# A change to a kernel

A Trainium2 kernel in Tile. Each change is traced through the code before it is run; then its result is given, and at the end why.

## The inputs

From the reference program:

~~~python
D_MODEL = 1024
BATCH = 1
SEQ = 256
DEPTH = 2
MLA_HEADS = 8
MLA_Q_RANK = 512
MLA_KV_RANK = 256
MLA_NOPE = 128
MLA_ROPE = 64
MLA_V = 128
ROPE_THETA = 10000.0
Q_BLOCK = 128
NSA_HEADS = 16
NSA_GROUPS = 4
NSA_DK = 96
NSA_DV = 64
CMP_LEN = 32
CMP_STRIDE = 16
SEL_BLOCK = 64
SEL_TOPN = 16
WINDOW = 512
NSA_Q_BLOCK = 64
N_BRANCH = 3
FORCE = 1e6
REL_BUCKETS = 32
REL_MAX_DIST = 128
D_FF = 2816
N_EXPERTS = 8
TOP_K = 2
D_FF_EXPERT = 3584
MOE_BLOCK = 256
LN_EPS = 1e-5
RMS_EPS = 1e-6
kernel_name = 'hybrid_mla_nsa_deepnorm_moe'
~~~

The reference program's inputs, by name, type and shape:

~~~text
x: float32 [1, 256, 1024]
mla_w_in: float32 [1, 1024, 832]
mla_q_norm: float32 [1, 512]
mla_w_q_up: float32 [1, 512, 1536]
mla_kv_norm: float32 [1, 256]
mla_w_kv_up: float32 [1, 256, 2048]
mla_w_out: float32 [1, 1024, 1024]
nsa_w_in: float32 [1, 1024, 3504]
nsa_cmp_pe_k: float32 [1, 32, 96]
nsa_cmp_w1_k: float32 [1, 32, 96, 96]
nsa_cmp_w2_k: float32 [1, 96, 96]
nsa_cmp_pe_v: float32 [1, 32, 64]
nsa_cmp_w1_v: float32 [1, 32, 64, 64]
nsa_cmp_w2_v: float32 [1, 64, 64]
nsa_w_out: float32 [1, 1024, 1024]
rel_bias: float32 [32, 16]
ffn_w_gate: float32 [1, 1024, 2816]
ffn_w_up: float32 [1, 1024, 2816]
ffn_w_down: float32 [1, 2816, 1024]
moe_w_router: float32 [1, 1024, 8]
moe_w_gate: float32 [1, 8, 1024, 3584]
moe_w_up: float32 [1, 8, 1024, 3584]
moe_w_down: float32 [1, 8, 3584, 1024]
ln_mix_g: float32 [2, 1024]
ln_mix_b: float32 [2, 1024]
ln_ffn_g: float32 [2, 1024]
ln_ffn_b: float32 [2, 1024]
~~~

## The kernel

This version passes the check below. Parts that the changes do not touch are left out, as marked.

~~~python
import math
from collections import deque
from contextlib import ExitStack
import concourse.bass as bass
import concourse.tile as tile
from concourse import mybir
F32 = mybir.dt.float32
F32R = mybir.dt.float32r
I32 = mybir.dt.int32
AF = mybir.ActivationFunctionType
ALU = mybir.AluOpType
AX = mybir.AxisListType
D = 1024
# ... lines 14 to 17 left out
E = 8
FE = 3584
FF = 2816
NJ = FE // 512
def body(tc, a, out, tap=None, upto=9):
# ... lines 23 to 25 left out
    ctx.enter_context(tc.manual_schedule(engines={mybir.EngineType.PE}))
    man = ctx.enter_context(ExitStack())
    man.enter_context(tc.manual_schedule(engines={mybir.EngineType.DVE, mybir.EngineType.Activation, mybir.EngineType.Pool}))
    cp = ctx.enter_context(tc.tile_pool(name="const", bufs=1))
    st = ctx.enter_context(tc.tile_pool(name="stream", bufs=1))
    xp = ctx.enter_context(tc.tile_pool(name="xs", bufs=1))
# ... lines 32 to 38 left out
    def f(ap):
        return ap.bitcast(F32)
# ... lines 41 to 51 left out
    def load(src, shape, where=None):
# ... lines 53 to 56 left out
        if where is None:
# ... lines 58 to 60 left out
        if isinstance(where, list):
# ... lines 62 to 69 left out
        if isinstance(src, list):
# ... lines 71 to 73 left out
        elif len(src.shape) == 4:
# ... lines 75 to 86 left out
    def split_half(raw, i, own=None, later=False, done=None, n_=None):
        r, n, (na, nb) = raw
        h = n // 2
        if own is not None:
            hi, lo = (z[:, i * 1024:(i + 1) * 1024] for z in own)
        else:
            if n_ is None:
# ... lines 94 to 97 left out
        act.copy(hi[:, :h], src)
        def rest():
            (pool if later == "pool" else dve).tensor_tensor(lo[:, :h], src, f(hi[:, :h]), op=ALU.subtract)
            if done:
                done()
        los.append(rest)
        if later is not True:
            flush()
        return tuple(t[:, :h].rearrange("p (a b) -> p a b", b=nb) for t in (hi, lo))
    def split(raw):
        na, nb = raw[2]
        parts = [split_half(raw, i) for i in range(2)]
        def w(k, c0=0, c1=None):
            return tuple(t[:, k % (na // 2), c0:nb if c1 is None else c1] for t in parts[k // (na // 2)])
# ... lines 112 to 114 left out
    class Chunk:
        def __init__(self, key, src, shape, uses, own, auto):
            self.key, self.src, self.shape, self.own, self.auto = key, src, shape, own, auto
            self.where, self.prev = None, []
            self.uses = [uses, uses]
            self.raw, self.parts, self.blocked = None, [None, None], own is not None
            self.whole = [False, False]
            self.plain = False
    plan, chunks, halves, ring, nload, last_in = [], {}, deque(), deque(), [0], {}
    places = {"raw": s_raw, "four": lambda: four()}
    for z in ("xna", "xnb", "lng", "xTh", "xTl"):
        places[z] = slot(xp, z)
    for z in ("s1", "s2", "x3Th", "x3Tl"):
        places[z] = lambda z=z: slot(ep, z)()
# ... lines 129 to 131 left out
    def add(key, src, shape, uses, own=None, auto=True, where="raw", plain=False):
        c = Chunk(key, src, shape, uses, own, auto)
        c.plain = plain
        for z in dict.fromkeys(where) if isinstance(where, list) else [where]:
            q = last_in.setdefault(z, [])
            m = {"raw": NR, "four": 99, "xe": 2}.get(z, 1)
            if len(q) >= m:
                c.prev.append(q[-m])
            q.append(c)
        c.where = [places[z] for z in where] if isinstance(where, list) else places[where]
        plan.append(c)
        chunks[key] = c
        if not plain:
            halves.extend([(c, 0), (c, 1)])
    def fetch(c):
        assert all(z.whole[1] for z in c.prev), c.key
        c.raw = load(c.src() if callable(c.src) else c.src, c.shape, c.where)
    def loads():
        while nload[0] < len(plan):
            c = plan[nload[0]]
            if c.auto:
                if not all(z.whole[1] for z in c.prev):
# ... lines 154 to 156 left out
    def pump(n=1, later=False):
        for _ in range(n):
# ... lines 159 to 161 left out
            if c.raw is None or c.blocked:
                return
            if c.own is None:
                if not free:
                    if ring[0][0].uses[ring[0][1]] > 0:
                        return
                    free.append(ring.popleft()[2])
                    if len(free) + len(ring) > ring_n[0]:
                        given.append(free.pop())
                        continue
                n_ = free.popleft()
                ring.append((c, i, n_))
            elif i == 0:
                c.own = c.own()
            halves.popleft()
            def done(c=c, i=i):
                c.whole[i] = True
                loads()
            c.parts[i] = split_half(c.raw, i, c.own, later, done, None if c.own else n_)
    def raw_of(*key):
        c = chunks[key]
        assert c.plain and c.raw is not None, key
        return [z.rearrange("p (a b) -> p a b", b=c.shape[1]) for z in c.raw[0]]
    def used(*key):
        chunks[key].uses, chunks[key].whole = [0, 0], [True, True]
        loads()
    def get(*key):
        c = chunks[key]
        na, nb = c.shape
        def w(k, c0=0, c1=None):
            i = k // (na // 2)
            while c.parts[i] is None:
                m = len(halves)
                pump()
                assert len(halves) < m, (key, k, halves[0][0].key, ring[0][0].key if ring else None)
            if not c.whole[i]:
                flush()
            c.uses[i] -= 1
            assert c.uses[i] >= 0, key
            return tuple(t[:, k % (na // 2), c0:nb if c1 is None else c1] for t in c.parts[i])
# ... lines 202 to 204 left out
    def mm3(o, l, r, first, last):
        lh, ll = l
        rh, rl = r
        pe.matmul(o, lh, rh, start=first, stop=False)
        pe.matmul(o, lh, rl, start=False, stop=False)
        pe.matmul(o, ll, rh, start=False, stop=last)
# ... lines 211 to 223 left out
    x0 = xp.tile([128, 2, D], F32, tag="xna", bufs=1, name="x0")
    for t in range(2):
        sp.dma_start(x0[:, t, :], a["x"][0, t * 128:(t + 1) * 128, :])
# ... lines 227 to 241 left out
    def own_m():
        return [ep.tile([128, 2048], F32R, tag=z, bufs=1, name=nm("wom")) for z in ("y", "s2")]
# ... lines 244 to 269 left out
    cols = [(k, c, c0 + 128 * c) for k, c0, n in cols for c in range(n)]
    for i in range(0, len(cols), 2):
        for j, (k, c, c0) in enumerate(cols[i:i + 2]):
            ctile[k, c] = i // 2, j
        add(("ct", i // 2), [wn[:, :, c0:c0 + 128] for _, _, c0 in cols[i:i + 2]], (16, 128), 8)
    if len(cols) % 2:
        c = plan[-1]
        c.uses[1], c.whole[1] = 0, True
        halves.pop()
    for kp in range(4):
# ... lines 280 to 285 stand in the diff
        k, e, j, i = key[:4]
        w = a[{"mg": "moe_w_gate", "mu": "moe_w_up", "md": "moe_w_down"}[k]][0]
        w = w[0] if e == 0 else w[bass.ds(order[e], 1)][0]
        if k == "md":
            if key[4:]:
                return w[j * 512:(j + 1) * 512, i * 512:(i + 1) * 512].rearrange("(k p) n -> p k n", p=128)
            r0 = j * 512 + i * 256
            return w[r0:r0 + 256, :].rearrange("(k p) n -> p k n", p=128)
        return w.rearrange("(k p) n -> p k n", p=128)[:, 4 * i:4 * i + 4, j * 512:(j + 1) * 512]
    def moe_keys():
        prev = None
        for e in range(E):
            for j in range(NJ):
                for k in ("mg", "mu"):
                    yield from ((k, e, j, i) for i in range(2))
                if prev:
                    yield from (("md", *prev, i) for i in range(2))
                prev = e, j
        yield from (("md", *prev, i, 1) for i in range(2))
    first = [["four"] * 2] * 4 + ["raw"] * 5 + ["s1", "xe", "xTh", "xTl", "xna", "xe", "s2", "x3Tl", ["whi", "wlo"]]
    then = ["raw"] * 5 + ["s1", "xTh", "xTl", "xna", "s2", "x3Tl", ["whi", "wlo"]]
    keys = list(moe_keys())
    seq = first + then * 4 + (then + ["x3Th"]) * 30
    for n, key in enumerate(keys):
        where = seq[n]
# ... lines 311 to 317 stand in the diff
    o_ = 0
    for k, n in CONST_COLS:
        off[k] = C[:, o_:o_ + n]
        o_ += n
    ident = off["ident"]
# ... lines 323 to 329 stand in the diff
    sin = off["sin"].rearrange("p (t n) -> p t n", t=2)
    nsin = off["nsin"].rearrange("p (t n) -> p t n", t=2)
    ones = cp.tile([128, 128], F32, name="ones")
    pool.memset(ones, 1.0)
    nhalf = cp.tile([128, 1], F32, name="nhalf")
    pool.memset(nhalf, -0.5)
    gq = cp.tile([128, 6], F32, name="gq")
    wrs = cp.tile([128, 8, 16], F32R, name="wrs")
    def bc_load(g, b, p=None, tag="lng"):
# ... lines 339 to 345 left out
    def evac2(hi, lo, src, hv=None):
        act.copy(hi, src)
        dve.tensor_tensor(lo, src, f(hi), op=ALU.subtract)
    def transpose_x(xn, xT, t, kk, bank=None):
        p = (bank or pT)()
        for i in range(4):
            k = 4 * kk + i
            pe.transpose(p[:, i * 128:(i + 1) * 128], xn[:, t, k * 128:(k + 1) * 128], ident)
        evac2(*(z[:, 4 * kk:4 * kk + 4, t * 128:(t + 1) * 128] for z in xT), p.rearrange("p (k n) -> p k n", k=4))
    def rpow(o, i):
        pool.tensor_tensor(o, i, nhalf.to_broadcast(list(i.shape)) if i.shape[-1] > 1 else nhalf, op=ALU.pow)
    H = [slice(0, 512), slice(512, 1024)]
# ... lines 358 to 361 left out
    def ln_square(sm, r, hf, scr):
        if hf == 0:
            dve.tensor_scalar(sm[:, 2:3], sm[:, 0:1], -2.0 / D, None, op0=ALU.mult)
        act.activation(scr, r[:, H[hf]], AF.Square, bias=sm[:, 2:3], accum_out=sm[:, 3 + hf:4 + hf])
    def ln_mean(sm):
        dve.tensor_scalar(sm[:, 5:6], sm[:, 0:1], sm[:, 1:2], -1.0 / D, op0=ALU.add, op1=ALU.mult)
        act.activation(sm[:, 6:7], sm[:, 5:6], AF.Square, bias=sm[:, 2:3], scale=-1.0)
    def ln_rstd(sm):
        dve.tensor_scalar(sm[:, 7:8], sm[:, 3:4], sm[:, 4:5], 1.0 / D, op0=ALU.add, op1=ALU.mult)
        dve.tensor_scalar(sm[:, 7:8], sm[:, 7:8], sm[:, 6:7], LN_EPS, op0=ALU.subtract, op1=ALU.add)
        rpow(sm[:, 8:9], sm[:, 7:8])
    def ln_gain(sm, r, z, g, hf):
        dve.scalar_tensor_tensor(z[:, H[hf]], r[:, H[hf]], sm[:, 5:6], g[:, H[hf]], op0=ALU.add, op1=ALU.mult)
    def ln_out(sm, z, b, hf):
        dve.scalar_tensor_tensor(z[:, H[hf]], z[:, H[hf]], sm[:, 8:9], b[:, H[hf]], op0=ALU.mult, op1=ALU.add)
    def ln_tile(xr, hsrc, xn, t, g, b):
        r = xn[:, t, :]
        sm = ln_sums()
        def s1():
            scr = ln_scr()
            for i, c in enumerate(H):
                dve.scalar_tensor_tensor(r[:, c], xr[:, t, c], ALPHA, hsrc[i], op0=ALU.mult, op1=ALU.add,
# ... lines 384 to 397 left out
    for kk in range(2):
        for t in range(2):
            transpose_x(x0, xT, t, kk, pT if kk else pA)
# ... lines 401 to 416 left out
    pe.transpose(p[:, :6], gn, ident[:6, :6])
    dve.tensor_copy(gq, p[:, :6])
    for j in (6, 0, 1, 2, 3, 4, 5):
        for k in (6, 7):
            latent(j, k)
        if j == 6:
            act.copy(krl, krp[:64, :256])
# ... lines 424 to 427 left out
        dve.scalar_tensor_tensor(lT[1][:, j, :], p, gq[:, j:j + 1], f(lT[0][:, j, :]), op0=ALU.mult, op1=ALU.subtract)
# ... lines 429 to 438 left out
    def q_rope(t):
# ... lines 440 to 442 left out
        pqr.append(p)
    def q_heads(c):
# ... lines 445 to 451 left out
        def put(p, h0):
            dve.tensor_tensor(qn[:, h0:h0 + 2, :], p.rearrange("p (i n) -> p i n", i=2),
                              rbc[:, 0, None, :].to_broadcast([128, 2, 256]), op=ALU.mult)
# ... lines 455 to 458 left out
    def rope_k():
# ... lines 460 to 462 left out
        dve.tensor_tensor(tm[:, :, 0, :], krv[:, :, 1, :], nsin, op=ALU.mult)
        dve.tensor_tensor(tm[:, :, 1, :], krv[:, :, 0, :], sin, op=ALU.mult)
        for t in range(2):
            dve.tensor_tensor(kc_[:, t], krv[:, t], cos[:, t, None, :].to_broadcast([128, 2, 32]), op=ALU.mult)
# ... lines 467 to 469 left out
    def rope_kT():
        p = pT()
        for t in range(2):
            pe.transpose(p[:, t * 128:(t + 1) * 128], kr2[:, t].rearrange("p c n -> p (c n)"), ident)
        act.copy(krT, p[:, :256])
    rt = {}
    def rope_q(t):
# ... lines 477 to 480 left out
        dve.tensor_tensor(t1.rearrange("p (h n) -> p h n", h=16), qr[:, t, :].rearrange("p (h n) -> p h n", h=16),
                          cos[:, t, None, :].to_broadcast([128, 16, 32]), op=ALU.mult)
        dve.tensor_tensor(t2v[:, :, 0, :], qv[:, :, 1, :], nsin[:, t, None, :].to_broadcast([128, 8, 32]), op=ALU.mult)
        dve.tensor_tensor(t2v[:, :, 1, :], qv[:, :, 0, :], sin[:, t, None, :].to_broadcast([128, 8, 32]), op=ALU.mult)
        dve.tensor_tensor(t1, t1, t2, op=ALU.add)
        rt[t] = t1
    def rope_qT(t):
        p = pT()
        for c in range(4):
            pe.transpose(p[:, c * 128:(c + 1) * 128], rt[t][:, c * 128:(c + 1) * 128], ident)
        act.copy(qrT[:, :, t * 128:(t + 1) * 128], p.rearrange("p (c n) -> p c n", c=4))
    def kv_heads(c):
        def keys(hp):
# ... lines 494 to 498 left out
            h0 = 4 * c + 2 * hp
            dve.tensor_tensor(kn[:, h0:h0 + 2, :], p.rearrange("p (i n) -> p i n", i=2),
                              rbc[:, 1, None, :].to_broadcast([128, 2, 256]), op=ALU.mult)
# ... lines 502 to 514 left out
    for q, (n, s2) in enumerate(((512.0, 192.0), (256.0, 1.0))):
        dve.tensor_scalar(rnat[:, q, :], psn[:, 2 * q:2 * q + 2], s2 / n, s2 * RMS_EPS, op0=ALU.mult, op1=ALU.add)
# ... lines 517 to 519 left out
    for t in range(2):
        pe.transpose(p[:, t * 64:(t + 1) * 64], krl[:, t * 128:(t + 1) * 128], ident[:64, :64])
    act.copy(kr, p[:, :128].rearrange("p (t n) -> p t n", t=2))
# ... lines 523 to 528 left out
    for q in range(2):
        for t in range(2):
            dve.tensor_scalar(dg[:, q, t, :], ident, rnat[:, q, t:t + 1], None, op0=ALU.mult)
# ... lines 532 to 537 left out
    act.copy(rbc, p.rearrange("p (q n) -> p q n", q=2))
    pq.append(go(1))
# ... lines 540 to 555 left out
    x1 = xp.tile([128, 2, D], F32, tag="xnb", bufs=1, name="x1")
    aS = {}
    BL = ((0, 0, 128), (1, 128, 256))
    def att_s(h0):
        ps = [pB(), pB()]
        for t, c0, nk in BL:
            for i, p in enumerate(ps):
                pe.matmul(p[:, c0:c0 + nk], qn[:, h0 + i, t * 128:t * 128 + 128], kn[:, h0 + i, :nk], start=True, stop=False)
            for i, p in enumerate(ps):
                c = slice(64 * i, 64 * i + 64)
                pe.matmul(p[:, c0:c0 + nk], qrT[c, h0 // 2, t * 128:t * 128 + 128], krT[c, :nk], start=False, stop=True)
        for i, p in enumerate(ps):
            sm_ = mp.tile([128, 384], F32, tag="s", bufs=3, name=nm("s"))
            nmx = mp.tile([128, 4], F32, tag="nmx", bufs=3, name=nm("nmx"))
            for t, c0, nk in BL:
                dve.tensor_tensor_reduce(sm_[:, c0:c0 + nk], p[:, c0:c0 + nk], trim[:, 256 - nk:], -1.0, 3e38,
                                         ALU.add, ALU.min, nmx[:, t:t + 1])
                act.activation(sm_[:, c0:c0 + nk], sm_[:, c0:c0 + nk], AF.Exp, bias=nmx[:, t:t + 1], scale=-1.0,
                               accum_out=nmx[:, 2 + t:3 + t])
            aS[h0 + i] = sm_, nmx
    def att_d(h):
# ... lines 577 to 579 left out
        for t, c0, nk in BL:
            dve.tensor_scalar(sm_[:, c0:c0 + nk], sm_[:, c0:c0 + nk], nmx[:, t:t + 1], None, op0=ALU.mult)
    def att_t(h):
        sm_, _ = aS.pop(h)
        p = pT()
        for b in range(3):
            pe.transpose(p[:, b * 128:(b + 1) * 128], sm_[:, b * 128:(b + 1) * 128], ident)
        pt_ = mp.tile([128, 384], F32, tag="pt", bufs=2, name=nm("ptT"))
        act.copy(pt_, p[:, :384])
# ... lines 589 to 595 left out
    def accum(acc, t, w, lhs, kp, nk, kks=(0, 1)):
        if acc[t] is None:
            acc[t] = [pA(), pA()]
        for kk in kks:
            k = 2 * kp + kk
            for hf in range(2):
                mm3(acc[t][hf], lhs(k, t * 128, t * 128 + 128), w(kk, hf * 512, hf * 512 + 512), k == 0, k == nk - 1)
    acc = [None, None]
    def cut(pair):
        return lambda k, c0, c1: (pair[0][:, k, c0:c1], pair[1][:, k, c0:c1])
    def wo(t, kp, kks=(0, 1)):
        accum(acc, t, get("mo", kp), cut(oT), kp, 8, kks)
# ... lines 608 to 633 left out
    fp = fl.enter_context(tc.tile_pool(name="ffn", bufs=1))
# ... lines 635 to 638 left out
    L = [ln_tile(x0, acc[t], x1, t, g_ln, b_ln) for t in range(2)]
# ... lines 640 to 644 left out
    transpose_x(x1, xT, 0, 0)
    transpose_x(x1, xT, 0, 1)
    wo(1, 3, (1,))
    if upto <= 1:
        now(L[1])
        if tap:
            tap("x1", x1)
# ... lines 652 to 663 left out
    def nat(q, i, t, ks=range(8)):
        if (i, t) not in pn:
            pn[i, t] = pB() if i == 0 else pA()
        c0 = 256 * (q == "u")
        for k in ks:
            mm3(pn[i, t][:, c0:c0 + 256], sl(xT, slice(None), k, slice(t * 128, t * 128 + 128)), get(q, i)(k),
                k == 0, k == 7)
    hn = {}
    def nat_h(i, t):
        p = pn.pop((i, t))
        sg = fp.tile([128, 256], F32, tag="sg", bufs=2, name=nm("sg"))
        hn[i, t] = fp.tile([128, 256], F32, tag="hh0", bufs=4, name=nm("hh"))
        act.activation(sg, p[:, :256], AF.Silu)
        dve.tensor_tensor(hn[i, t], sg, p[:, 256:], op=ALU.mult)
    def nat_T(i):
        hT = h_tiles()
# ... lines 680 to 710 left out
    def ffn_gu(i):
        hT = h_tiles()
# ... lines 713 to 718 left out
        for c in range(2):
            p = pp[c]
            sg = fp.tile([128, 256], F32, tag="sg", bufs=2, name=nm("sg"))
            hh = fp.tile([128, 256], F32, tag="hh", bufs=2, name=nm("hh"))
# ... lines 723 to 726 left out
    acc = [None, None]
# ... lines 728 to 772 left out
    tp = ctx.enter_context(tc.tile_pool(name="four", bufs=1))
    def four(dt=F32):
        return tp.tile([128, 1024], dt, tag="four", bufs=4, name=nm("four"))
# ... lines 776 to 789 left out
    def t_tile(key, c, p, ks=range(8)):
# ... lines 791 to 793 left out
    def heads_T(key, put, scale=None, eng=None):
# ... lines 795 to 840 left out
    ce = cl.enter_context(tc.tile_pool(name="cmp", bufs=1))
# ... lines 842 to 851 left out
    act.copy(wrs[:, :, 0:8], wr)
    dve.tensor_tensor(wrs[:, :, 8:16], wr, f(wrs[:, :, 0:8]), op=ALU.subtract)
# ... lines 854 to 859 left out
    pe.transpose(p[:96, :32], pe_n[:, :96], ident[:32, :32])
    pe.transpose(p[:64, 32:64], pe_n[:, 96:], ident[:32, :32])
    act.copy(pek, p[:96, :32])
    act.copy(pev, p[:64, 32:64])
    w1k = [four()[:96, :768].rearrange("p (l e) -> p l e", l=8) for _ in range(4)]
# ... lines 865 to 878 left out
    def cmp_x(srcT, pe_t, dd, nc_):
        nl_ = 32 // nc_
        X = ce.tile([128, nl_, 4, 15], F32, name=nm("X"))
        for c in range(nc_):
            for g in range(4):
                base = srcT[:, g, :]
                win = bass.AP(tensor=base.tensor, offset=base.offset + c, ap=[base.ap[0], [nc_, nl_], [16, 15]])
                dve.tensor_tensor(X[c * dd:(c + 1) * dd, :, g, :], win,
                                  pe_t[:, c::nc_, None].to_broadcast([dd, nl_, 15]), op=ALU.add)
        return X
    def cmp_hidden(X, w1, dd, nc_, dst):
        nl_ = 32 // nc_
        p = pT()
        for l in range(nl_):
            pe.matmul(p[:dd, :60], w1(l), X[:nc_ * dd, l].rearrange("p g n -> p (g n)"),
# ... lines 894 to 897 left out
        act.copy(h, p[:dd, :60])
        dve.tensor_tensor(u, h, h, op=ALU.mult)
        dve.tensor_scalar(u, u, 0.044715, 1.0, op0=ALU.mult, op1=ALU.add)
        dve.tensor_tensor(u, u, h, op=ALU.mult)
# ... lines 902 to 905 left out
        dve.tensor_tensor(dst, hv3, uv3, op=ALU.mult)
# ... lines 907 to 923 left out
    act.copy(kcmpT[:, :, :15], p[:96, :60].rearrange("p (g n) -> p g n", g=4))
    T = [four().rearrange("p (h n) -> p h n", h=4) for _ in range(4)]
# ... lines 926 to 929 left out
    def bias(g, h, j0, n, step=1):
        z = T[g] if h is None else T[g][:, h, :]
# ... lines 932 to 943 left out
    def cmp_s(g):
# ... lines 945 to 955 left out
        dve.tensor_reduce(m0, s8, axis=AX.X, op=ALU.max)
        dve.tensor_tensor(s8, s8, m0[:, :, None].to_broadcast([128, 8, 16]), op=ALU.subtract)
        act.activation(s8, s8, AF.Exp)
        cS[g] = s, m
    def cmp_d(g):
# ... lines 961 to 964 left out
        for t in range(2):
            dve.tensor_tensor(s[:, t], s[:, t], cmask[:, t, None, :].to_broadcast([128, 4, 16]), op=ALU.mult)
        dve.tensor_reduce(m0, s8, axis=AX.X, op=ALU.add)
        dve.scalar_tensor_tensor(m[:, 0], m[:, 0], 1e-30, igv[:, :, 4 * g:4 * g + 4, 0], op0=ALU.max, op1=ALU.mult)
        dve.reciprocal(m1, m0)
        dve.tensor_tensor(pc.rearrange("p t h n -> p (t h) n")[:, :, :16], s8,
                          m1[:, :, None].to_broadcast([128, 8, 16]), op=ALU.mult)
    def cmp_t(g):
        p = pT()
        for t in range(2):
            pe.transpose(p[:, t * 128:(t + 1) * 128], pc[:, t].rearrange("p h n -> p (h n)"), ident)
        aC[g] = lp.tile([128, 256], F32, tag="pcT", bufs=2, name=nm("pcT"))
        act.copy(aC[g], p[:, :256])
# ... lines 978 to 991 left out
    for i in range(4):
        act.copy(vcmp[32 * i:32 * i + 32, :, i, :], p[32 * i:32 * i + 32, :256].rearrange("p (g n) -> p g n", g=4))
# ... lines 994 to 1008 left out
    def nsa_d(g, i, t, sm):
        s, m = sm
        h, nk = 4 * g + i, 128 * (t + 1)
        dve.scalar_tensor_tensor(m[:, 0:2], m[:, 2:4], 1e-30, igv[:, t, h, 1:3], op0=ALU.max, op1=ALU.mult)
        dve.reciprocal(m[:, 2:4], m[:, 0:2])
        for b in range(2):
            c = slice(b * nk, (b + 1) * nk)
            dve.tensor_scalar(s[:, c], s[:, c], m[:, 2 + b:3 + b], None, op0=ALU.mult)
    def nsa_t(t, sm, eng):
# ... lines 1018 to 1020 left out
        for b in range(nb):
            pe.transpose(p[:, b * 128:(b + 1) * 128], s[:, b * 128:(b + 1) * 128], ident)
        sT = lp.tile([128, 512], F32, tag="sT", bufs=4, name=nm("sT"))
        (dve.tensor_copy if eng is dve else act.copy)(sT[:, :nb * 128], p[:, :nb * 128])
        return sT
    O, late = {}, []
    def nsa_v(g, i, t, sTs):
# ... lines 1028 to 1038 left out
        if i == 3:
            late.append((g, t))
# ... lines 1041 to 1047 left out
    for _ in range(2):
        x = xe_tile()
        oT.append(tuple(z.rearrange("p (c n) -> p c n", c=4) for z in (x[:, :1024], x[:, 1024:])))
    acc = [None, None]
    def wo(t, kp, kks=(0, 1)):
        accum(acc, t, get("no", kp), lambda k, c0, c1: tuple(z[:, k % 4, c0:c1] for z in oT[k // 4]), kp, 8, kks)
    steps = [(g, 2 * c + q, t) for g in range(4) for c in range(2) for t in range(2) for q in range(2)]
    aS, aT = {}, {}
    LS, LT = 2, 4
    NS = len(steps)
    auto[0] = False
    for n in range(NS + LT):
        if n < NS:
            g, i, t = steps[n]
            if n % 8 == 0:
                if g > 0:
                    qg = qn_
                if g < 3:
                    qn_, th = q_group(g + 1)
                    fq.extend(th)
                else:
                    chunks["no", 1].blocked = False
                    fq.extend([lambda t=t, kp=kp, kk=kk: wo(t, kp, (kk,)) for t, kp in ((0, 0), (0, 1), (0, 2))
                               for kk in range(2)])
            aS[n] = nsa_s(g, i, t, qg)
        if 0 <= n - 1 < NS:
            nsa_d(*steps[n - 1], aS[n - 1])
# ... lines 1075 to 1079 left out
        for x, off in zip(('a', 'b', 's', 'd', 't'), (7, 7, 7, 8, 9)):
            m = n - off + 8
# ... lines 1082 to 1088 left out
        if 0 <= n - LS < NS:
            aT[n - LS] = nsa_t(steps[n - LS][2], aS.pop(n - LS), dve if n in (1, 2, 4, 9, 10, 12, 17, 18, 20, 25, 26, 28, 33, 34, 36) else act)
        while late:
            nsa_o(*late.pop(0))
        if 0 <= n - LT < NS and (n - LT) % 2:
            nsa_v(*steps[n - LT], [aT.pop(n - LT - 1), aT.pop(n - LT)])
# ... lines 1095 to 1104 left out
    ep = el.enter_context(tc.tile_pool(name="moe", bufs=1))
# ... lines 1106 to 1125 left out
    x3T = (ep.tile([128, 8, 256], F32R, tag="x3Th", name="x3Th"), ep.tile([128, 8, 256], F32R, tag="x3Tl", name="x3Tl"))
    lg = ep.tile([128, 2, 8], F32, name="lg")
    lgT = ep.tile([16, 256], F32, name="lgT")
    two = ep.tile([16, 8], F32, name="two")
    dve.tensor_tensor(two, ident[:16, 0:8], ident[:16, 8:16], op=ALU.add)
    sel = ep.tile([128, 2, 8], F32, name="sel")
    choice = ep.tile([128, 6, 8], F32, name="choice")
    posm, coef = choice[:, 0:2], choice[:, 2:4]
    cs = ep.tile([128, 2, 2], F32, name="cs")
    cmp = ep.tile([128, 2, 128], F32, tag="hTp", bufs=1, name="cmp")
    cmp = [cmp[:, i].rearrange("p (t e f) -> p t e f", t=2, e=8) for i in range(2)]
    L = [ln_tile(x2, acc[t], x3, t, g_ln, b_ln) for t in range(2)]
# ... lines 1138 to 1160 left out
    def logits():
# ... lines 1162 to 1168 left out
        act.copy(lgT, q)
# ... lines 1170 to 1174 left out
    def choose():
        lj = lg[:, :, None, :].to_broadcast([128, 2, 8, 8])
        le = lg[:, :, :, None].to_broadcast([128, 2, 8, 8])
        c0, c1 = cmp
        dve.tensor_tensor(c0, lj, le, op=ALU.is_equal)
        dve.tensor_tensor(c0, c0, jlt[:, None].to_broadcast([128, 2, 8, 8]), op=ALU.mult)
        dve.tensor_tensor(c1, lj, le, op=ALU.is_gt)
        dve.tensor_tensor(c0, c0, c1, op=ALU.add)
        dve.tensor_reduce(sel, c0, axis=AX.X, op=ALU.add)
        dve.tensor_scalar(sel, sel, 1.5, None, op0=ALU.is_lt)
        dve.tensor_reduce(cs[:, 0], lg, axis=AX.X, op=ALU.max)
        dve.tensor_tensor(coef, lg, cs[:, 0, :, None].to_broadcast([128, 2, 8]), op=ALU.subtract)
        act.activation(coef, coef, AF.Exp)
    def weigh():
        dve.tensor_tensor(coef, coef, sel, op=ALU.mult)
        dve.tensor_reduce(cs[:, 0], coef, axis=AX.X, op=ALU.add)
        dve.reciprocal(cs[:, 1], cs[:, 0])
        dve.tensor_tensor(coef, coef, cs[:, 1, :, None].to_broadcast([128, 2, 8]), op=ALU.mult)
    def scale(t):
        act.activation(y[:, t, :], x3[:, t, :], AF.Copy, scale=ALPHA)
# ... lines 1195 to 1212 stand in the diff
        pe.matmul(p[:, 8:16], utri, sel[:, 1, :], start=True, stop=False)
        pe.matmul(p[:, 8:16], ones, sel[:, 0, :], start=False, stop=True)
        pe.matmul(p[:, 16:24], ones, sel[:, 0, :], start=True, stop=False)
        pe.matmul(p[:, 16:24], ones, sel[:, 1, :], start=False, stop=True)
# ... lines 1217 to 1225 stand in the diff
        w = four()
        key, rank = w[:, 0:8], w[:, 8:16]
        gt, at = (w[:, i:i + 64].rearrange("p (a b) -> p a b", a=8) for i in (64, 128))
        z = w[:, 256:640].rearrange("p (q a b) -> p q a b", q=6, a=8)
        dve.scalar_tensor_tensor(key, cnt, 8.0, tie, op0=ALU.mult, op1=ALU.add)
        dve.tensor_tensor(gt, key[:, None, :].to_broadcast([128, 8, 8]), key[:, :, None].to_broadcast([128, 8, 8]),
                          op=ALU.is_gt)
        dve.tensor_reduce(rank, gt, axis=AX.X, op=ALU.add)
        dve.tensor_tensor(at, rank[:, None, :].to_broadcast([128, 8, 8]),
                          turn[:, :, None].to_broadcast([128, 8, 8]), op=ALU.is_equal)
# ... lines 1236 to 1247 stand in the diff
            mm3(p, sl(x3T, slice(None), kk, slice(t * 128, t * 128 + 128)), w(k), kk == 0, kk == 7)
    def gather(e, base):
        G = {"n": None}
        def onehot():
            oh = ep.tile([128, 2, 128], F32R, tag="oh", bufs=2, name=nm("oh"))
            ohT = ep.tile([128, 2, 128], F32R, tag="ohT", bufs=2, name=nm("ohT"))
            slot_of = iota[:, base:base + 128]
            if base == 0:
                slot_of = ep.tile([128, 128], F32, tag="slot", bufs=1, name=nm("slot"))
                dve.scalar_tensor_tensor(slot_of, upper, fold[:, e:e + 1], iota[:, :128], op0=ALU.mult, op1=ALU.add)
            for t in range(2):
                dve.tensor_scalar(oh[:, t, :], slot_of, by[0][:, t, e:e + 1], None, op0=ALU.is_equal)
            G["oh"], G["ohT"] = oh, ohT
            x = ep.tile([128, 2048], F32R, tag="x3Th", bufs=1, name=nm("xe")) if (e, base) == (0, 0) else xe_tile()
            G["xe"] = x.rearrange("p (k n) -> p k n", k=8)
        S = {}
        def tokens(kk, i0):
# ... lines 1265 to 1267 left out
            for i in range(i0, i0 + 2):
                k = 4 * kk + i
                for t in range(2):
                    pe.matmul(p[:, i * 128:(i + 1) * 128], x3[:, t, k * 128:(k + 1) * 128], f(G["oh"][:, t, :]),
                              start=t == 0, stop=t == 1)
            if i0:
                evac2(*(G["xe"][:, 4 * kk:4 * kk + 4, q:q + 128] for q in (0, 128)), p.rearrange("p (k n) -> p k n", k=4))
        def onehot_T():
            p = pT()
            for t in range(2):
                pe.transpose(p[:, t * 128:(t + 1) * 128], f(G["oh"][:, t, :]), ident)
            act.copy(G["ohT"], p[:, :256].rearrange("p (t n) -> p t n", t=2))
        return G, [onehot] + [lambda kk=kk, i0=i0: tokens(kk, i0) for kk in range(2) for i0 in (0, 2)] + [onehot_T]
    def hid(pg, pu):
        sh = four()
        sg, hh = sh[:, :512], sh[:, 512:]
        act.activation(sg, pg, AF.Silu)
        dve.tensor_tensor(hh, sg, pu, op=ALU.mult)
# ... lines 1286 to 1315 stand in the diff
            for t in range(2):
# ... lines 1317 to 1323 stand in the diff
    def dense_u(t, kh):
        dense(pu[t], t, get("mu", 0, 0, kh), kh)
    hds = []
    def hidden(t):
        hh = hid(pg[t], pu[t])
        hd = four(F32R)
        hds.append((hd[:, :512], hd[:, 512:]))
        evac2(*hds[t], hh)
    if not tap:
# ... lines 1333 to 1347 left out
    y = ep.tile([128, 2, D], F32, tag="y", name="y")
# ... lines 1349 to 1356 left out
    G0, th = gather(0, 0)
# ... lines 1358 to 1365 left out
    hidden(1)
    pre("g", 3, 0)
    now(th[1:5])
    pump(1)
    hT0 = hid_G(G0)
    pump(1)
    ring_n[0] -= 1
    th[5]()
    pump(1)
# ... lines 1375 to 1382 stand in the diff
        if key in chunks:
            chunks[key].uses = [u + d for u in chunks[key].uses]
    def passes(n, steps, pre=None, post=None):
        def three():
            for o, x, (rh, rl), first, last in steps:
                mm(o, x[:, 0:128], rh, first, False)
                mm(o, x[:, 0:128], rl, False, False)
                mm(o, x[:, 128:256], rh, False, last)
        def two():
            whole(pre)
            for o, x, (rh, rl), first, last in steps:
                mm(o, x[:, 64:192], rh, first, False)
                mm(o[:64], x[:, 0:64], rl, False, last)
            whole(post)
# ... lines 1397 to 1420 stand in the diff
        if auto[0]:
            pump(n)
    def half_ffn(which, e, j, G, hold=False, pre=None):
        p = pA()
        n = G["n"]
        for kh in range(2):
            w = wmoe(which, e, j, kh)
            kept((which, e, j, kh), 1)
            ws = [w(k) for k in range(4)]
            passes(n, [(p, G["xe"][:, 4 * kh + k, :], ws[k],
# ... lines 1431 to 1433 left out
                auto[0] = False
            rest()
            fill(2)
        if n is not None:
            act.copy(low[64:128], p[64:128])
        return p
    def whole(p):
        if p is not None:
            mm(p[:64], shift, low, False, True)
# ... lines 1443 to 1457 stand in the diff
            return
        w = wmoe(*key)
# ... lines 1460 to 1472 stand in the diff
        oo = four(F32R)
        oo = oo[:, :512], oo[:, 512:]
        evac2(*oo, acc[hf])
        return oo
    def scatter(e, oo, ohT, hf, t, sums=None):
        c = slice(hf * 512, hf * 512 + 512)
        p = pT()
        pe.matmul(p, ohT[:, t, :], oo[hf][0], start=True, stop=False)
        pe.matmul(p, ohT[:, t, :], oo[hf][1], start=False, stop=True)
        dve.scalar_tensor_tensor(y[:, t, c], p, by[0][:, 2 + t, e:e + 1], y[:, t, c], op0=ALU.mult, op1=ALU.add,
# ... lines 1483 to 1488 stand in the diff
                if prev is not None and prev[:2] == (e, j):
                    continue
# ... lines 1491 to 1503 stand in the diff
                last = n == len(todo) - 1 and j == NJ - 1
                pu = half_ffn("mu", e, j, G, last, pg)
                auto[0] = bool(halves)
                if prev is not None:
                    pe_, pj, pG = prev[:3]
                    if pj == 0:
                        acc = [pB(), pB()]
                    same = pe_ == e
# ... lines 1512 to 1528 stand in the diff
        if end is not None:
            end(lambda hf: down(e, NJ - 1, hT, acc, hf, G["n"]), lambda hf: oo.append(outs(acc, hf)),
                lambda hf, t, sums: scatter(e, oo, G["ohT"], hf, t, sums))
            return
        for i in range(2):
            down(e, NJ - 1, hT, acc, i, G["n"])
        for hf in range(2):
            oo.append(outs(acc, hf))
        for hf in range(2):
            for t in range(2):
                scatter(e, oo, G["ohT"], hf, t)
    sums = [ln_sums() for _ in range(2)]
    def n_square(t, hf, scr):
        ln_square(sums[t], y[:, t, :], hf, scr)
    def n_gain(t, hf, z):
        ln_gain(sums[t], y[:, t, :], z[:, t, :], g_ln, hf)
    def n_out(t, hf, z):
        ln_out(sums[t], z[:, t, :], b_ln, hf)
        sp.dma_start(out[0, t * 128:(t + 1) * 128, H[hf]], z[:, t, H[hf]])
# ... lines 1548 to 1560 left out
    def end(dn, ev_, sc):
        scr, z = norm_tiles()
        dn(0)
        ev_(0)
        fq.extend([lambda: None, lambda: (sc(0, 0, sums), n_square(0, 0, scr)), lambda: sc(0, 1, sums)])
        dn(1)
        ev_(1)
        n_square(1, 0, scr)
        sc(1, 0, sums)
        n_square(0, 1, scr)
        sc(1, 1, sums)
        ln_mean(sums[0])
# ... lines 1573 to 1589 stand in the diff
        scr, z = norm_tiles()
        for t in range(2):
            for hf in range(2):
                dve.tensor_reduce(sums[t][:, hf:hf + 1], y[:, t, H[hf]], axis=AX.X, op=ALU.add)
                n_square(t, hf, scr)
        ln_mean(sums[0])
        n_gain(0, 0, z)
        norm_rest(z)
# ... lines 1598 to 1604 stand in the diff
    i = np.arange(128)
    c["ident"] = np.eye(128)
    c["tri"] = np.concatenate([np.zeros((128, 128)), np.where(i[None, :] > i[:, None], NEG, 0.0)], 1)
    c["utri"] = (i[:, None] < i[None, :]).astype(np.float64)
    c["iota"] = np.tile(np.arange(256.0), (128, 1))
    e = np.arange(8)
    c["jlt"] = np.tile((e[None, :] < e[:, None]).astype(np.float64).reshape(1, 64), (128, 1))
    n = np.arange(16)
    cm = [((128 * t + i[:, None]) >= 16 * n[None, :] + 31) & (n[None, :] < 15) for t in range(2)]
    c["cmask"] = np.concatenate(cm, 1)
    freq = np.power(np.float32(10000.0), -np.arange(32, dtype=np.float32) / np.float32(32))
    ang = np.arange(256, dtype=np.float32)[:, None] * freq[None, :]
    lay = lambda z: np.concatenate([z[:128], z[128:]], 1)
    c["cos"], c["sin"] = lay(np.cos(ang)), lay(np.sin(ang))
# ... lines 1619 to 1624 stand in the diff
    dist = 255 - idx
    nn = np.maximum(dist, 0)
    nf = np.maximum(nn, 1).astype(np.float32)
    large = 16 + (np.log(nf / np.float32(16)) / np.float32(math.log(8.0)) * np.float32(16)).astype(np.int32)
    bk = np.where(nn < 16, nn, np.minimum(large, 31))
    oh = np.zeros((33, 384), np.float32)
    oh[np.where(dist < 0, 32, bk), 383 - idx] = 1.0
    return {"consts": np.ascontiguousarray(packed), "bucket": oh}
_INS = ["x", "mla_w_in", "mla_q_norm", "mla_w_q_up", "mla_kv_norm", "mla_w_kv_up", "mla_w_out",
        "nsa_w_in", "nsa_cmp_pe_k", "nsa_cmp_w1_k", "nsa_cmp_w2_k", "nsa_cmp_pe_v", "nsa_cmp_w1_v",
# ... lines 1635 to 1642 left out
    data = {n: _np.ascontiguousarray(inputs[n]) for n in _INS}
# ... lines 1644 to 1653 left out
~~~

## The check

Each version is built for the chip and then run in the instruction-level simulator with its race detector on. The run must end, and the outputs must be finite and agree with the reference within bounds. A version can fail by a data race, a semaphore race, a deadlock, NaN or inf, wrong values, a read of memory that it has not written, or a refusal by the build. The simulator fills memory that was never written with NaN and refuses most reads of bytes that still belong to an earlier tile. Tile gives a tile its slot at its first write; tiles of one tag take their slots in the order in which the code first writes them, while other ready work may be reordered; a deadlock over slots is found when the kernel is built. The race detector takes semaphore waits and drains, with what follows from them, as order. Queue order serves between TensorE's matmuls and transposes, except in the row-tile case below; on another engine it does not order a compute instruction's write after an earlier compute instruction's read, whatever the distance. It also counts as data races, when nothing orders them, two engines on one PSUM bank and 32-partition quadrant, reads included; two matmuls from different row tiles of one tiling mode into one bank and quadrant; and two Pool instructions in which different Q7 cores both read or both write the same 16 partitions, the cores being counted from each operand's start partition. A wait on an engine's compute instruction covers its earlier compute instructions. Most reads of SBUF or PSUM bytes last written under another tensor's name are refused, padding included.

## Change 1, to the kernel above

~~~diff
--- before.py
+++ after.py
@@ -280,6 +280,8 @@
         add(("no", kp), *rows(a["nsa_w_out"][0], kp), 4, own_x if kp == 1 else None,
             where=["xnb", "lng", "raw", "raw"][kp])
     order = [0]
+    def plain_down(e, i):
+        return i == 1 if e == 0 else e in (2, 4, 6, 7)
     def moe_shape(key):
         return (4, 512) if key[0] != "md" or key[4:] else (2, 1024)
     def moe_src(key):
@@ -311,7 +313,7 @@
         if n == len(keys) - 1 and not isinstance(where, list):
             where = seq[n + 1] if isinstance(seq[n + 1], list) else seq[n:n + 2]
         add(key, lambda key=key: moe_src(key), moe_shape(key), 4 if n < 4 else 2, own_m if n == 0 else None, auto=n >= len(first), where=where,
-            plain=key[0] == "md" and key[3] == 1 and not key[4:])
+            plain=key[0] == "md" and not key[4:] and plain_down(*key[1:4:2]))
     loads()
     sp.dma_start(C[:, 128:], a["consts"][:, 128:])
     off = {}
@@ -323,7 +325,7 @@
     trim = off["tri"]
     utri = off["utri"]
     iota = off["iota"]
-    tie, turn = off["tie"], off["turn"]
+    tie, turn, power = off["tie"], off["turn"], off["power"]
     jlt = off["jlt"].rearrange("p (a b) -> p a b", a=8)
     cmask = off["cmask"].rearrange("p (t n) -> p t n", t=2)
     cos = off["cos"].rearrange("p (t n) -> p t n", t=2)
@@ -1195,18 +1197,14 @@
     cnt = choice[:, 4]
     pool.tensor_copy(choice[:, 5], iota[:, 0:8])
     ordered = ep.tile([128, 6, 8], F32, name="ordered")
-    most = ordered[0:1, 0:2].rearrange("p a b -> p (a b)")[:, 0:9]
-    ordi = ep.tile([1, 16], I32, name="ordi")
+    most = ordered[0:1, 0, 0:1]
+    ordi = ep.tile([1, 24], I32, name="ordi")
     fold = ep.tile([128, 8], F32, name="fold")
     upper = ep.tile([128, 128], F32, name="upper")
     dve.tensor_scalar(upper, iota[:, :128], 64.0, -64.0, op0=ALU.is_ge, op1=ALU.mult)
-    twice = ep.tile([128, 128], F32, name="twice")
-    pool.memset(twice, 0.0)
-    for i in range(2):
-        act.copy(twice[0:64, 64 * i:64 * i + 64], ident[0:64, 0:64])
     shift = ep.tile([128, 64], F32R, name="shift")
     act.copy(shift, ident[:, 64:128])
-    cnti = ep.tile([1, 9], I32, name="cnti")
+    cnti = ep.tile([1, 2], I32, name="cnti")
     def slots():
         p = pT()
         pe.matmul(p[:, 0:8], utri, sel[:, 0, :], start=True, stop=True)
@@ -1217,9 +1215,9 @@
         dve.scalar_tensor_tensor(posm, p[:, :16].rearrange("p (t e) -> p t e", t=2), 1.0, sel, op0=ALU.add, op1=ALU.mult)
         dve.tensor_scalar(posm, posm, -1.0, None, op0=ALU.add)
         dve.tensor_copy(cnt, p[:, 16:24])
-        dve.tensor_copy(most[:, 0:8], cnt[0:1])
-        dve.tensor_reduce(most[:, 8:9], cnt[0:1], axis=AX.X, op=ALU.max)
-        dve.tensor_copy(cnti, most)
+        dve.tensor_reduce(most, cnt[0:1], axis=AX.X, op=ALU.max)
+        dve.tensor_copy(cnti[:, 0:1], cnt[0:1, 0:1])
+        dve.tensor_copy(cnti[:, 1:2], most)
         dve.tensor_scalar(fold, cnt, 64.5, None, op0=ALU.is_lt)
     by = [choice]
     def arrange():
@@ -1236,12 +1234,17 @@
         dve.tensor_tensor(z, choice[:, :, None, :].to_broadcast([128, 6, 8, 8]),
                           at[:, None].to_broadcast([128, 6, 8, 8]), op=ALU.mult)
         dve.tensor_reduce(ordered, z, axis=AX.X, op=ALU.add)
-        dve.tensor_copy(ordi.rearrange("p (a b) -> p a b", a=2), ordered[0:1, 4:6])
         dve.tensor_scalar(fold, ordered[:, 4], 64.5, None, op0=ALU.is_lt)
+        dve.tensor_tensor(key[0:1], fold[0:1], power[0:1], op=ALU.mult)
+        dve.tensor_reduce(rank[0:1, 0:1], key[0:1], axis=AX.X, op=ALU.add)
+        dve.tensor_copy(ordi[:, :16].rearrange("p (a b) -> p a b", a=2), ordered[0:1, 4:6])
+        dve.tensor_copy(ordi[:, 16:17], rank[0:1, 0:1])
         by[0] = ordered
         val = nc.values_load_multi_w_load_instructions
         order.extend(val(ordi[0:1, 9:16], engines=[mybir.EngineType.SP], min_val=0, max_val=7)[1])
-        counts.extend(val(ordi[0:1, 1:8], engines=[mybir.EngineType.PE], min_val=0, max_val=256)[1])
+    def small_ones():
+        return nc.values_load_multi_w_load_instructions(ordi[0:1, 16:17], engines=[mybir.EngineType.PE], min_val=0,
+                                                        max_val=255)[1][0]
     def dense(p, t, w, kh):
         for k in range(4):
             kk = 4 * kh + k
@@ -1286,30 +1289,37 @@
         return hh
     def hT_tiles():
         return four(F32R).rearrange("p (c n) -> p c n", c=4)
-    def hT_evac(p, both=False):
-        hT = hT_tiles()
+    def hT_evac(p, e, tail=False):
         p = p.rearrange("p (c n) -> p c n", c=4)
-        m = 4 if both else 2
-        act.copy(hT[:, :m, :128], p[:, :m])
-        as_is = None
-        if not both:
+        m = 4 if tail else 4 - 2 * plain_down(e, 0) - 2 * plain_down(e, 1)
+        hT = as_is = None
+        if m:
+            hT = hT_tiles()
+            act.copy(hT[:, :m, :128], p[:, :m])
+        if m == 2:
             as_is = ep.tile([128, 2, 128], F32, tag="hTp", bufs=1, name=nm("hTp"))
-            act.copy(as_is, p[:, 2:])
-        dve.tensor_tensor(hT[:, :m, 128:], p[:, :m], f(hT[:, :m, :128]), op=ALU.subtract)
-        return hT, as_is
-    def hid_T(hh, n, both=False):
+        elif m == 0:
+            as_is = four()[:, :512].rearrange("p (c n) -> p c n", c=4)
+        if m < 4:
+            act.copy(as_is, p[:, m:])
+        if m:
+            dve.tensor_tensor(hT[:, :m, 128:], p[:, :m], f(hT[:, :m, :128]), op=ALU.subtract)
+        return [(c, hT) if c < m else (c - m, as_is) for c in range(4)]
+    def hid_T(hh, n, e, tail=False):
         p = pT()
-        def each(m, w):
+        if n is None:
             for c in range(4):
-                m(p[:, c * 128:(c + 1) * 128], hh[:, c * 128:(c + 1) * 128], w)
-        if n is None:
-            each(pe.transpose, ident)
+                pe.transpose(p[:, c * 128:(c + 1) * 128], hh[:, c * 128:(c + 1) * 128], ident)
         else:
-            with tc.If(n > 64) as big:
-                each(pe.transpose, ident)
+            with tc.If(is_big(n)) as big:
+                for c in range(4):
+                    pe.transpose(p[:, c * 128:(c + 1) * 128], hh[:, c * 128:(c + 1) * 128], ident)
             with big.Else():
-                each(lambda *z: pe.matmul(*z, start=True, stop=True), twice)
-        return hT_evac(p, both)
+                for c in range(4):
+                    for q in range(1 if not tail and plain_down(e, c // 2) else 2):
+                        o = c * 128 + 64 * q
+                        pe.transpose(p[:, o:o + 64], hh[0:64, c * 128:(c + 1) * 128], ident[0:64, 0:64])
+        return hT_evac(p, e, tail)
     def hid_G(G):
         p = pT()
         for c in range(4):
@@ -1317,7 +1327,7 @@
                 for q in range(2):
                     pe.matmul(p[:, c * 128:(c + 1) * 128], hds[t][q][:, c * 128:(c + 1) * 128], G["oh"][:, t, :],
                               start=t == 0 and q == 0, stop=t == 1 and q == 1)
-        return hT_evac(p)
+        return hT_evac(p, 0)
     pg, pu = [pA(), pA()], [pA(), pA()]
     def dense_g(t, kh):
         dense(pg[t], t, get("mg", 0, 0, kh), kh)
@@ -1375,8 +1385,12 @@
     pre("g", 3, 1)
     loads()
     auto[0] = True
-    counts = list(nc.values_load_multi_w_load_instructions(cnti[0:1, 0:1], engines=[mybir.EngineType.PE], min_val=0,
-                                                           max_val=256)[1])
+    count0 = nc.values_load_multi_w_load_instructions(cnti[0:1, 0:1], engines=[mybir.EngineType.PE], min_val=0,
+                                                      max_val=256)[1][0]
+    def is_big(n):
+        return n[0] > 64 if n[1] is None else (n[0] & n[1]) < 1
+    def is_small(n):
+        return n[0] < 65 if n[1] is None else (n[0] & n[1]) > 0
     low = xp.tile([128, 512], F32R, tag="lnsc", bufs=1, name="low")
     pool.memset(f(low[0:64]), 0.0)
     def kept(key, d):
@@ -1397,24 +1411,25 @@
         if n is None:
             three()
             return
-        with tc.If(n > 64) as big:
+        with tc.If(is_big(n)) as big:
             three()
         with big.Else():
             two()
-    def plain(n, steps):
+    def plain(n, steps, post=None):
         def one():
-            for o, x0, w0, x1, w1, last in steps:
-                mm(o, x0, w0, False, False)
+            for o, x0, w0, x1, w1, first, last in steps:
+                mm(o, x0, w0, first, False)
                 mm(o, x1, w1, False, last)
         if n is None:
             one()
             return
-        with tc.If(n > 64) as big:
+        with tc.If(is_big(n)) as big:
             one()
         with big.Else():
-            for o, x0, w0, x1, w1, last in steps:
-                mm(o[0:64], x0[:, 0:64], w0, False, last)
-                mm(o[64:128], x1[:, 64:128], w1, False, last)
+            for o, x0, w0, x1, w1, first, last in steps:
+                mm(o[0:64], x0[:, 0:64], w0, first, last)
+                mm(o[64:128], x1[:, 0:64], w1, first, last)
+            whole(post)
     def mm(o, l, r, first, last):
         pe.matmul(o, l, r, start=first, stop=last, skip_group_check=True)
     def rest(n=4):
@@ -1443,15 +1458,15 @@
     def down(e, j, hT, acc, i, n, post=None):
         tail = (e, j) == (E - 1, NJ - 1)
         key = ("md", e, j, i, *[1] * tail)
-        hT, as_is = hT
-        if i == 1 and not tail:
+        if not tail and plain_down(e, i):
             own = key in chunks and any(chunks[key].uses)
             if own:
                 w = raw_of(*key)
             else:
                 w = [z.rearrange("p (a b) -> p a b", a=1) for z in load(moe_src(key), moe_shape(key))[0]]
-            plain(n, [(acc[hf], as_is[:, 0], w[0][:, 0, H[hf]], as_is[:, 1], w[1][:, 0, H[hf]], j == NJ - 1)
-                      for hf in range(2)])
+            (c0, h0), (c1, h1) = hT[2 * i:2 * i + 2]
+            plain(n, [(acc[hf], h0[:, c0, :128], w[0][:, 0, H[hf]], h1[:, c1, :128], w[1][:, 0, H[hf]],
+                       j == 0 and i == 0, j == NJ - 1 and i == 1) for hf in range(2)], post)
             if own:
                 used(*key)
             rest()
@@ -1460,13 +1475,14 @@
         if tail:
             for c0 in (0, 2):
                 kept(key, 1)
-                passes(n, [(acc[i], hT[:, c, :], w(c), False, c == 3) for c in (c0, c0 + 1)])
+                passes(n, [(acc[i], hT[c][1][:, c, :], w(c), False, c == 3) for c in (c0, c0 + 1)])
                 kept(key, -1)
                 fill(2)
             return
         kept(key, 1)
-        passes(n, [(acc[hf], hT[:, 2 * i + kk, :], w(kk, hf * 512, hf * 512 + 512),
-                    j == 0 and kk == 0, False) for kk in range(2) for hf in range(2)], post=post)
+        passes(n, [(acc[hf], hT[2 * i + kk][1][:, 2 * i + kk, :], w(kk, hf * 512, hf * 512 + 512),
+                    j == 0 and i == 0 and kk == 0, j == NJ - 1 and i == 1 and kk == 1)
+                   for kk in range(2) for hf in range(2)], post=post)
         kept(key, -1)
         rest()
     def outs(acc, hf):
@@ -1483,6 +1499,7 @@
                                  accum_out=sums[t][:, hf:hf + 1] if sums is not None else None)
     def run(todo, G, prev, end=None):
         pend = None
+        small = []
         for n, (e, base) in enumerate(todo):
             nxt = None
             for j in range(NJ):
@@ -1491,13 +1508,15 @@
                 pg = half_ffn("mg", e, j, G)
                 if prev is not None:
                     phT = prev[3]()
-                if j == 2 and len(order) == 1:
+                if j == 1 and len(order) == 1:
                     arrange()
                 if j == 1 and n > 0:
                     fq.extend([lambda hf=hf, t=t, a=pend: scatter(*a, hf, t) for hf in range(2) for t in range(2)])
                 if j == 3 and n + 1 < len(todo):
                     nxt, th = gather(*todo[n + 1])
-                    nxt["n"] = counts[todo[n + 1][0]]
+                    if not small:
+                        small.append(small_ones())
+                    nxt["n"] = small[0], 1 << todo[n + 1][0]
                     th[0]()
                 if j == NJ - 2 and nxt is not None:
                     fq.extend(th[1:])
@@ -1512,17 +1531,17 @@
                     down(pe_, pj, phT, acc, 0, pG["n"], pu if same else None)
                     fill(99)
                     if not same and G["n"] is not None:
-                        with tc.If(G["n"] < 65):
+                        with tc.If(is_small(G["n"])):
                             whole(pu)
                     hh = hid(pg, pu)
                     if last:
-                        hT = hid_T(hh, G["n"], e == E - 1)
+                        hT = hid_T(hh, G["n"], e, e == E - 1)
                     down(pe_, pj, phT, acc, 1, pG["n"])
                     if pj == NJ - 1:
                         pend = (pe_, [outs(acc, hf) for hf in range(2)], pG["ohT"])
                 else:
                     hh = hid(pg, pu)
-                prev = (e, j, G, lambda hh=hh, n=G["n"]: hid_T(hh, n))
+                prev = (e, j, G, lambda hh=hh, n=G["n"], e=e: hid_T(hh, n, e))
             if nxt is not None:
                 G = nxt
         oo = []
@@ -1573,17 +1592,17 @@
         n_square(1, 1, scr)
         n_gain(0, 0, z)
         norm_rest(z)
-    G0["n"] = counts[0]
+    G0["n"] = count0, None
     run([(e, 0) for e in range(E)], G0, (0, 0, G0, lambda: hT0), end)
     auto[0] = False
     assert not halves and all(c.uses == [0, 0] for c in plan)
     man.close()
     free.clear()
     free.extend(z for z in range(HL) if z not in given)
-    vmax = nc.values_load(cnti[0:1, 8:9], min_val=0, max_val=256)
+    vmax = nc.values_load(cnti[0:1, 1:2], min_val=0, max_val=256)
     with tc.If(vmax > 128):
         for e in range(E):
-            with tc.If(nc.values_load((ordi if e else cnti)[0:1, e:e + 1], min_val=0, max_val=256) > 128):
+            with tc.If(nc.values_load(ordi[0:1, e:e + 1], min_val=0, max_val=256) > 128):
                 G, th = gather(e, 128)
                 now(th)
                 run([(e, 128)], G, None)
@@ -1598,7 +1617,7 @@
     el.close()
     ctx.close()
 CONST_COLS = [("ident", 128), ("tri", 256), ("utri", 128), ("iota", 256), ("jlt", 64), ("cmask", 32),
-              ("cos", 64), ("sin", 64), ("nsin", 64), ("tie", 8), ("turn", 8)]
+              ("cos", 64), ("sin", 64), ("nsin", 64), ("tie", 8), ("turn", 8), ("power", 8)]
 def constants():
     import numpy as np
     c = {}
@@ -1619,6 +1638,7 @@
     c["nsin"] = -c["sin"]
     c["tie"] = np.tile(np.where(e == 0, 1e6, -e.astype(np.float64)), (128, 1))
     c["turn"] = np.tile(np.array([0.0, 1, 7, 2, 6, 3, 5, 4]), (128, 1))
+    c["power"] = np.tile(2.0 ** e, (128, 1))
     packed = np.concatenate([c[k].astype(np.float32) for k, _ in CONST_COLS], 1)
     assert packed.shape[1] == sum(n for _, n in CONST_COLS)
     idx = np.arange(384)
~~~

### Trace

1. The hunks in order.
- `plain_down(e, i)`: new predicate; for e=0 only i=1, for e in 2, 4, 6, 7 both halves, for e in 1, 3, 5 neither.
- `add(..., plain=...)`: `key[1:4:2]` is (e, i); changes which "md" chunks skip the split ring.
- `power` constant read from `C`.
- `most` shrinks to one element, `ordi` grows to 24, `cnti` shrinks to 2, `twice` is removed.
- `slots`: writes `cnti[0]` from `cnt`, `cnti[1]` from `most`.
- `arrange`: forms a bitmask from `fold` and `power` into `ordi[16]`; `small_ones` loads it on PE.
- `hT_evac`: m is 4, 2 or 0; m=0 takes `as_is` from tag "four"; returns four (index, tile) pairs.
- `hid_T`: the Else branch becomes 64-wide transposes into the PSUM tile `p`.
- `hid_G`: passes e=0 to `hT_evac`; `count0`, `is_big`, `is_small`: branch conditions.
- `plain`: takes `first` and `post`; reads `x1[:, 0:64]`.
- `down`: start and stop flags, new indexing of `hT`.
- `run`: `arrange` at j=1, mask loaded at j=3.
- Overflow section and constants: `cnti[0:1, 1:2]`, `ordi` for every e, 8 more columns.

2. Is the mask right? `fold` is 1 where `ordered[:, 4]` < 64.5, by turn. The sum of `fold * 2**e` is at most 255, matching `max_val=255`. `is_big` is `(n[0] & n[1]) < 1`, so a clear bit means big, and `is_small` is its complement. `key[0:1]` and `rank[0:1, 0:1]` are rewritten after their last use in `gt` and `at`; `arrange` runs under Tile, which adds the waits. `ordi[16]` is written at e=0, j=1 and loaded at j=3. Columns 17 to 23 are never read. `ordi[0]` holds the count of turn 0, which `tie` (1e6 at e=0) pins to expert 0, so the overflow read is equivalent.

3. Which turns are small? 256 tokens with two experts each give 512 assignments over 8 experts, mean 64. If all eight counts were at least 65 the sum would be at least 520, so some expert is small on any input. `turn` = [0, 1, 7, 2, 6, 3, 5, 4] maps turn to rank: turn 2 gets rank 7, turn 4 rank 6, turn 6 rank 5, turn 7 rank 4. Turn 2 is thus the smallest of the seven experts other than expert 0. It is big only if those seven hold at least 455 assignments almost evenly, which a router over drawn inputs is very unlikely to give. The Else branches run for e=2 with near certainty.

4. What does `hid_T` write for e=2, small, not tail? `range(1 if not tail and plain_down(e, c // 2) else 2)` gives q=0 only, for all four c. The writes are `p[:, o:o + 64]` with o = 0, 128, 256, 384. Columns 64–127, 192–255, 320–383 and 448–511 of this `pT()` tile get no write in that branch. Before the change the matmul against `twice` [128, 128] wrote all 128 columns of each block.

5. What reads `p`? For e=2, m = 4 − 2 − 2 = 0, so `act.copy(as_is, p[:, m:])` reads `p[:, 0:]`, shape [128, 4, 128], all 512 columns. Half of them were not written for this tile on the path taken. The bank's previous user left them: an earlier `pT()` tile such as a `scatter` or `tokens` result. The first occurrence is at e=2, j=1, when `prev[3]()` runs `hid_T` for (2, 0). If expert 0 is small, it comes earlier: at e=0, c=2 and 3 get q=0 only, and `act.copy(as_is, p[:, 2:])` reads columns 320–383 and 448–511. The If branch writes those columns in the traced program, but only one branch executes. The definition of `pT` is left out; it is called as an allocator everywhere. The check refuses most reads of bytes last written under another tensor's name, padding included, and these reads are of that kind.

6. Would the values matter if the read were let through? The small branch of `plain` uses `x0[:, 0:64]` and `x1[:, 0:64]` only, both within the written columns. The stale half lands in `as_is` and is consumed by no matmul. The fault is the read itself, not a wrong result.

7. Are the new transposes legal? Input `hh[0:64, c*128:(c+1)*128]`, fp32 in SBUF, identity `ident[0:64, 0:64]`, output [128, 64] fp32 in PSUM: the contraction is 64 on both operands, from partition 0. All are in one row tile, so queue order serves between them. In `half_ffn` the small path copies `low[64:128]` from `p[64:128]` and `whole` adds it into `p[:64]`, so rows 0–63 of `hh` hold the finished tokens. For e=1, 3, 5 and the tail, q=0 and 1 fill all 512 columns, and `x[:, 64:192]` still meets hi then lo of the same tokens.

8. Do the start flags in `plain` clear each other? For e=2, j=0, i=0, `mm(o[0:64], ..., first)` and `mm(o[64:128], ..., first)` both start on one bank. The Trainium skill, "PSUM — Partial Sum Buffer", states that a starting matmul clears the bits of the bank only on the quadrants it writes. Quadrants 0–1 and 2–3 are disjoint, so both partial sums stand. `acc[0]` and `acc[1]` are separate tiles. In `passes` the added `i == 0` matters for e=1, 3, 5: at j=0, i=1 no restart occurs, and the stop falls at j=6, i=1, kk=1. `whole(post)` in the small plain branch folds `pu` before `hid(pg, pu)`, as `two` does.

9. Does the m=0 path exhaust tag "four" (bufs=4)? Per trip at e=2: `as_is`, then `sh` in `hid`, plus two tiles from `outs` at the change of expert, held until the scatters queued at j=1. m=0 takes one "four" tile where m=2 took one for `hT`; m=4 takes one also. The number taken is unchanged. In `passes`, `hT[2*i+kk][1][:, 2*i+kk, :]` is reached only with c < m. In `plain` for e=0, i=1, the pairs are (0, `as_is`), (1, `as_is`).

10. Does the chunk plan still close? A plain chunk is released by `used(*key)` and must have `raw` loaded, or `raw_of` asserts. The order of keys is unchanged, and the tail keys carry `key[4:]`, so they stay split. The bodies of `load`, `loads` and `wmoe` are partly left out, so the ring bookkeeping cannot be run to the end. The same holds for how the builder lowers `&` on a loaded value; the Trainium skill does not say. Space falls by 512 bytes per partition with `twice` and rises by tens of bytes.

11. Weighing. The one fault the printed lines show is steps 4–5: the ScalarE copy reads 512 PSUM columns where the small branch wrote 256, on every schedule once turn 2 (or expert 0) is small, which step 3 makes all but certain. It is met during the run, before any output is compared. A build refusal from the plan asserts or the `&` condition would come earlier but has no support in the lines. The forecast is a refused read of PSUM bytes that still hold an earlier tile's data, at `act.copy(as_is, p[:, m:])`.

Verdict before the run: it reads memory that it has not written, or goes out of bounds (chance of passing: 17 in 100).

### Result

The version read memory that it had not written, or went out of bounds.

~~~text
RuntimeError: Attempt to read data for psum tensor pt889_5834 (id: 236) accessed memory that's potentially conflicting with
  - pt834_5465 (line 46, 
~~~

## Trying a fix

Steps 4 and 5 found this: pt889_5834 is likely the `pT()` tile of `hid_T`, pt834_5465 the earlier one; the message is cut. Its reader's size is fixed outside the branch, so the repair must write all 512 columns: `q` must run over both values.

~~~diff
--- before.py
+++ after.py
@@ -1317,5 +1317,5 @@
             with big.Else():
                 for c in range(4):
-                    for q in range(1 if not tail and plain_down(e, c // 2) else 2):
+                    for q in range(2):
                         o = c * 128 + 64 * q
                         pe.transpose(p[:, o:o + 64], hh[0:64, c * 128:(c + 1) * 128], ident[0:64, 0:64])
~~~

Both branches now write all four 128-column blocks, so either `act.copy` in `hT_evac` reads only bytes of its own tile. The added transposes are the form already used for experts 1, 3 and 5; no tile or space is added, and `plain` still reads the first 64 columns. The remaining risk is a fault that the refusal hid, in the mask branches, the accumulation flags of `plain` or the overflow section. The printed arithmetic supports these, so a pass is likely. Chance of passing: 87 in 100.

The patched version passed the check.

The run confirms that with every column written the refusal goes and no other fault shows, though the patched version was not run on a chip. The patch cures the fault and gives up the saved transposes, counted for each call of `hid_T` on its small branch: four with both halves plain (outside the tail), two at expert 0. That the repair "must" write all 512 columns was too strong: by the code, a copy that reads only the written columns on the small path would also avoid the refused read, though that was not tried. "`plain` still reads the first 64 columns" holds for its small branch; the big one reads 128. That `pT()` supplied the named tile was a guess at left-out lines.

## Why change 1 failed

The deciding rule is the check's: most reads of bytes last written under another tensor's name are refused, this ScalarE copy's among them. In the version before the change `act.copy(as_is, p[:, 2:])` was protected by the matmul against `twice`, which wrote all 128 columns of each block in the Else branch.

By the code only the checker objects: the stale half reaches no matmul (not run on a chip).

The trace in hindsight. The forecast was right. Steps 4 and 5 decided it; their column ranges recount correctly. By the code the count in step 11, 512 columns read and 256 written, does not hold for expert 0, where that copy reads 256 with 128 written. Step 3 rested on a guess about the drawn inputs; the runs, where widening the small branch alone ended the refusal, bear out that a small branch of a plain turn ran, without saying whether e=0 or e=2. Step 5 rested on the left-out `pT`, step 10 on left-out `load`, `loads` and `wmoe` lines. The results settle the doubts of step 10: the plan asserts held and `&` on a loaded value was built. The patched version keeps the start flags of step 8 and the tag "four" use of step 9.

To carry over. When a change narrows what one branch of a `tc.If` writes into a tile, list the bytes written on that branch and compare them with the bytes that any read after the branch takes, such as the evacuation of a PSUM tile, even where later instructions ignore the extra ones.
